# A change to a kernel

A Trainium2 kernel in raw Bass. Each change is traced through the code before it is run; then its result is given, and at the end why.

## The inputs

From the reference program:

~~~python
D_MODEL = 2048
BATCH = 1
SEQ = 256
DEPTH = 1
CHUNK = 64
EPS = 1e-6
NEG_INF = -1e30
D_MIX = D_MODEL
DIFF_WIDTH = D_MIX // 2
GMLP_WIDTH = D_MIX - DIFF_WIDTH
DIFF_HEADS = 8
DIFF_QK_DIM = DIFF_WIDTH // DIFF_HEADS // 2
DIFF_V_DIM = 2 * DIFF_QK_DIM
ROPE_DIMS = DIFF_QK_DIM // 4
ROPE_THETA = 500000.0
Q_BLOCK = 128
GMLP_GROUPS = 8
GMLP_GROUP_CH = GMLP_WIDTH // GMLP_GROUPS
GMLP_LEN = 128
Q_COLS = DIFF_HEADS * 2 * DIFF_QK_DIM
K_COLS = DIFF_HEADS * 2 * DIFF_QK_DIM
V_COLS = DIFF_HEADS * DIFF_V_DIM
U_COLS = GMLP_WIDTH
Z_COLS = GMLP_WIDTH
IN_COLS = Q_COLS + K_COLS + V_COLS + U_COLS + Z_COLS
PEER_HEADS = 8
PEER_N_KEYS = 128
PEER_N_EXPERTS = PEER_N_KEYS * PEER_N_KEYS
PEER_QUERY_DIM = 256
PEER_HALF = PEER_QUERY_DIM // 2
PEER_TOPK = 16
PEER_TOKEN_BLOCK = 128
kernel_name = "hymba_diffattn_gmlp_peer_block"
_drawn_inputs = setup_inputs
def setup_inputs(seed: int = 0) -> dict:
    key = jax.random.key(seed)
    ks = jax.random.split(key, 20)
    f32 = jnp.float32
    nrm = lambda k, shape, s: jax.random.normal(k, shape, f32) * s
    gain = lambda k, shape: 1.0 + 0.02 * jax.random.normal(k, shape, f32)
    return {
        "x": jax.random.normal(ks[0], (BATCH, SEQ, D_MODEL), f32),
        "mix_norm_g": gain(ks[1], (DEPTH, D_MODEL)),
        "w_in": nrm(ks[2], (DEPTH, D_MODEL, IN_COLS), D_MODEL ** -0.5),
        "lambda_q1": nrm(ks[3], (DEPTH, DIFF_QK_DIM), 0.1),
        "lambda_k1": nrm(ks[4], (DEPTH, DIFF_QK_DIM), 0.1),
        "lambda_q2": nrm(ks[5], (DEPTH, DIFF_QK_DIM), 0.1),
        "lambda_k2": nrm(ks[6], (DEPTH, DIFF_QK_DIM), 0.1),
        "subln_g": gain(ks[7], (DEPTH, DIFF_V_DIM)),
        "gmlp_z_norm_g": gain(ks[8], (DEPTH, GMLP_WIDTH)),
        "gmlp_w_s": nrm(ks[9], (DEPTH, GMLP_GROUPS, GMLP_LEN, GMLP_LEN), GMLP_LEN ** -0.5),
        "gmlp_b_s": gain(ks[10], (DEPTH, GMLP_GROUPS, GMLP_LEN)),
        "gmlp_out_g": gain(ks[11], (DEPTH, GMLP_WIDTH)),
        "w_out": nrm(ks[12], (DEPTH, D_MIX, D_MODEL), D_MIX ** -0.5),
        "ffn_norm_g": gain(ks[13], (DEPTH, D_MODEL)),
        "peer_w_q": nrm(ks[14], (DEPTH, D_MODEL, PEER_HEADS * PEER_QUERY_DIM), D_MODEL ** -0.5),
        "peer_sub_keys": nrm(ks[15], (DEPTH, PEER_HEADS, 2, PEER_N_KEYS, PEER_HALF), PEER_HALF ** -0.5),
        "peer_u": nrm(ks[16], (DEPTH, PEER_N_EXPERTS, D_MODEL), D_MODEL ** -0.5),
        "peer_v": nrm(ks[17], (DEPTH, PEER_N_EXPERTS, D_MODEL), 0.3),
        "final_norm_g": gain(ks[18], (D_MODEL,)),
    }
def setup_inputs(seed=0):
    import zlib
    import numpy as np
    out = dict(_drawn_inputs(seed))
    spreads = {}
    factors = {'lambda_q1': 3.294,
     'lambda_q2': 64.0,
     'subln_g': 12.623,
     'gmlp_z_norm_g': 21.557,
     'gmlp_b_s': 18.962,
     'gmlp_out_g': 10.647,
     'ffn_norm_g': 11.407,
     'final_norm_g': 8.046}
    for name, (base, spread) in spreads.items():
        noise = np.random.default_rng([zlib.crc32(name.encode()), seed]).standard_normal(out[name].shape)
        drawn = base * np.exp(spread * noise) if base else spread * noise
        out[name] = __import__('jax').numpy.asarray(drawn.astype(out[name].dtype))
    for name, factor in factors.items():
        out[name] = (out[name] * factor).astype(out[name].dtype)
    return out
~~~

## The kernel

This version passes the check below. Parts that the changes do not touch are left out, as marked.

~~~python
import math
import numpy as np
import concourse.bass as bass
from concourse import mybir
from contextlib import ExitStack
FP32 = mybir.dt.float32
FP32R = mybir.dt.float32r
U32 = mybir.dt.uint32
ALU = mybir.AluOpType
ACT = mybir.ActivationFunctionType
AX = mybir.AxisListType
P = 128
T, D = 256, 2048
TT = T // P
KT = D // P
HALF = D // 2
BANK = 512
HEADS, QK, VD = 8, 64, 128
# ... lines 19 to 23 left out
PH, TOPK, NKEYS = 8, 16, 128
HC = 2 * PH
FLOOR = -3.0e38
NEG = -1e30
UNIT = 1024
N_PROJ, N_OUT, N_WQ = 5 * KT, 2 * KT, 2 * HC
OUT0 = N_PROJ
WQ0 = OUT0 + N_OUT
WQ_END = WQ0 + N_WQ
RAW_SLOTS, HI_SLOTS, LO_SLOTS = 4, 4, 2
# ... lines 34 to 42 stand in the diff
Q_, K_, V_, Z_, U_ = range(5)
COLS = {Z_: 4096, U_: 3072, Q_: 0, K_: 1024, V_: 2048}
ATT0 = 3 * KT
COMBOS = TT * HEADS
# ... lines 47 to 49 left out
PIECES = HC + 2 + PH + 2 * 7 + 1
PLAIN = set(range(HC)) | set(range(HC + 2, HC + 2 + PH))
# ... lines 52 to 57 left out
ROWS_SAVED_AT, ROWS_BACK_AT = 32, 35
TOKB = 4
N_BATCH = ND // TOKB
SPREAD0 = 60
SPREAD_END = SPREAD0 + N_BATCH
FIRST_WEIGHTS_AT = SPREAD_END + 2
def piece_counts():
# ... lines 65 to 67 left out
        counts[j] = n
        plain[j] = n > 0 and all((k + i) % PIECES in PLAIN for i in range(n))
        k += n
    assert k == 2 * PIECES
# ... lines 72 to 80 stand in the diff
W_PAIRS = 3
OUT_ORDER = [(0, 0), (1, 0), (0, 1), (1, 1), (2, 0), (3, 0), (2, 1), (3, 1)]
def by_pool(n):
    return n < N_U and n % 2 == 1 and PLAIN_STEP.get((n - 5) // 2, False)
LOW_COUNT = {n: sum(by_pool(i) == by_pool(n) for i in range(n + 1)) for n in range(N_U)}
LOW_COUNT |= {n: LOW_COUNT[N_U - 2] + 1 + (n - N_U) // 2 + 1 for n in range(N_U, N_U + N_V)}
assert not by_pool(N_U - 2) and not by_pool(N_U - 1)
def gated(j):
    return min(ND, max(0, TOKB * (j + 1 - SPREAD0)))
def hybrid_peer_block(nc, x, w_in, w_out, wq_t, keys_t, u_t, peer_u, peer_v, ws_t, bs_t, gain_t, ffn_gain, z_gain,
                      final_gain, lambdas, rope, out):
    ctx = ExitStack()
    with ctx:
        base = (nc.sbuf_base + 63) // 64 * 64
        def at(name, off, shape, dt=FP32):
            return nc.alloc_sbuf_tensor_at(name, shape, dt, offset=base + off)
        def sem(name):
            return ctx.enter_context(nc.semaphore(name))
        KB = 1024
        store = at("store", 0, [P, NKEYS, ND])
        X = at("X", 0, [P, TT, D])
        GRP = at("GRP", 16 * KB, [P, 5, TT, HALF])
        MIX = at("MIX", 56 * KB, [P, TT, D])
        QT = at("QT", 72 * KB, [P, HEADS, T])
        KTr = at("KTr", 80 * KB, [P, HEADS, T])
        PR = at("PR", 88 * KB, [P, 2, 2, T])
        AM = at("AM", 92 * KB, [P, 2, T])
        AT = at("AT", 94 * KB, [P, 2, P])
# ... lines 109 to 112 left out
        SQX = at("SQX", 88 * KB, [P, TT, D])
        ZG = at("ZG", 184 * KB, [P, HALF])
        WST = at("WST", 192 * KB, [P, GROUPS, P])
# ... lines 116 to 118 left out
        QTQ = at("QTQ", 60 * KB, [P, HC, T])
        CAND = at("CAND", 60 * KB, [P, PH, TOPK, TOPK])
        EQ = at("EQ", 68 * KB, [P, PH, TOPK, TOPK])
        S16 = at("S16", 84 * KB, [P, TT, HC, TOPK])
        I16 = at("I16", 86 * KB, [P, TT, HC, TOPK], U32)
        I16F = at("I16F", 88 * KB, [P, TT, HC, TOPK])
        BEST = at("BEST", 90 * KB, [P, PH, TOPK])
        CI = at("CI", 90 * KB + 512, [P, PH, TOPK], U32)
# ... lines 127 to 139 stand in the diff
        FJ = at("FJ", 8 * KB, [P, HALF])
        OUTB = at("OUTB", 12 * KB, [P, DT, T])
        RAW = at("RAW", 144 * KB, [P, RAW_SLOTS, UNIT])
        LO = at("LO", 160 * KB, [P, LO_SLOTS, UNIT], FP32R)
        RING_RAW = at("RING_RAW", 144 * KB, [P, RING, UNIT])
        RING_LO = at("RING_LO", 144 * KB, [P, RING, UNIT], FP32R)
        V_RAW = at("V_RAW", 128 * KB, [P, V_RING, UNIT])
# ... lines 147 to 161 stand in the diff
        W1 = at("W1", XT0, [P, 2, 2, ND], FP32R)
        W2 = at("W2", XT0 + 16 * ND, [P, 2, 2, ND], FP32R)
        WHL = [W0, W1, W2]
        IDENT = small("IDENT", [P, P])
        IOTA = small("IOTA", [P, NKEYS])
# ... lines 167 to 173 stand in the diff
        LS = small("LS", [P, 2, 2])
        RL = small("RL", [P, 2, 2])
        GM = small("GM", [P, 3, PH])
        TMP = small("TMP", [P, ND])
        DOTS = small("DOTS", [P, 2, NG])
# ... lines 179 to 185 stand in the diff
        x_ready, small_ready = [sem(f"x_ready{i}") for i in range(2)], sem("small_ready")
        late_ready, sq_ready, inv_ready, xs_last = sem("late_ready"), sem("sq_ready"), sem("inv_ready"), sem("xs_last")
        gain_ready, row_scales = sem("gain_ready"), sem("row_scales")
# ... lines 189 to 208 left out
        keys_ready = sem("keys_ready")
# ... lines 210 to 213 left out
        v_ready = [sem(f"v_ready{i}") for i in range(V_RING)]
        top_ready, low_dve, low_pool = sem("top_ready"), sem("low_dve"), sem("low_pool")
        top_used, low_used = sem("top_used"), sem("low_used")
# ... lines 217 to 225 stand in the diff
        out_tr, out_added = sem("out_tr"), sem("out_added")
        scaled, act_scaled, gained = sem("scaled"), sem("act_scaled"), sem("gained")
        fg_ready, fin, stored = sem("fg_ready"), sem("fin"), sem("stored")
        v_view = peer_v.rearrange("(e j) d -> e j d", j=NKEYS)
        def raw_of(n):
            return RING_RAW[:, n % RING, :] if n < N_U else V_RAW[:, V_PLACE[(n - N_U) % V_RING], :]
        def low_of(n):
            return RING_LO[:, n % RING, :] if n < N_U else V_LO[:, V_PLACE[(n - N_U) % V_RING], :]
# ... lines 234 to 237 left out
        def landing(n):
            return ring_ready[n % RING] if n < N_U else v_ready[(n - N_U) % V_RING]
# ... lines 240 to 243 left out
        def _(sp):
# ... lines 245 to 248 left out
            sp.dma_start(X[:, 1, 0:HALF], x[P:T, 0:HALF]).then_inc(x_ready[0], 16)
            for n in range(KT):
                if n == 2:
                    for tt in range(TT):
                        sp.dma_start(X[:, tt, HALF:D], x[tt * P:(tt + 1) * P, HALF:D]).then_inc(x_ready[1], 16)
# ... lines 254 to 270 left out
            for n in range(N_U + N_V):
# ... lines 272 to 275 left out
                elif n < RING:
                    sp.wait_ge(used, WQ_END - RING + n + 1)
                elif v < RING:
                    sp.wait_ge(low_used, n - RING + 1)
                elif v < V_RING:
                    sp.wait_ge(low_used, N_U)
                else:
                    sp.wait_ge(low_used, n - V_RING + 1)
                if n < N_U:
                    j, half = divmod(n, 2)
                    src = u_t[j, :, half * UNIT:(half + 1) * UNIT]
                else:
                    half, j = divmod(v, NKEYS)
# ... lines 289 to 292 left out
            for tt, cols, done, count in stores:
                sp.wait_ge(done, count)
                sp.dma_start(out[tt * P:(tt + 1) * P, cols], X1R[:, tt, cols]).then_inc(stored, 16)
            sp.wait_ge(stored, 16 * len(stores))
        @block.gpsimd
        def _(pool):
            nc.gpsimd.memset(IDENT[:], 0.0).then_inc(consts, 1)
# ... lines 300 to 305 left out
            pool.wait_ge(used, 4)
            pool.dma_start(ROPE[:], rope).then_inc(small_ready, 16)
            pool.dma_start(LAMV[:].rearrange("p a b -> p (a b)"), lambdas.broadcast_to([P, 4 * QK])).then_inc(small_ready, 16)
            pool.wait_ge(used, 10)
            pool.dma_start(WST[:], ws_t).then_inc(late_ready, 16)
            pool.dma_start(BS[:], bs_t).then_inc(late_ready, 16)
            pool.wait_ge(used, 16)
            pool.dma_start(ZG[:], z_gain.broadcast_to([P, HALF])).then_inc(late_ready, 16)
# ... lines 314 to 317 left out
            for n in range(BESIDE0 + 1, BESIDE1, 2):
                pool.wait_ge(hi_ready, n + 1)
                pool.wait_ge(used, n - (LO_SLOTS - 1))
                nc.gpsimd.tensor_tensor(LO[:, n % 2, :], RAW[:, n % 4, :], HI[:, n % 4, :].bitcast(FP32),
                                        ALU.subtract).then_inc(lo_ready[n % 2], 1)
            pool.wait_ge(x1_ready, 8)
            for tt in range(TT):
                pool.dma_start(x1_dram[tt * P:(tt + 1) * P, :], X[:, tt, :]).then_inc(x1_saved, 16)
# ... lines 326 to 346 stand in the diff
                    .then_inc(low_pool, 1)
# ... lines 348 to 358 stand in the diff
                    low(2 * j + 5)
                if j == ROWS_SAVED_AT:
                    pool.wait_ge(spk, 1)
# ... lines 362 to 381 stand in the diff
            assert not late
            pool.wait_ge(fg_ready, 16 * D // BANK)
            for tt in range(TT):
                pool.wait_ge(sums, 6 + tt + 1)
                nc.gpsimd.tensor_tensor(X1R[:, tt, 0:HALF], X1R[:, tt, 0:HALF], FG[:, 0:HALF], ALU.mult).then_inc(gained, 1)
        @block.scalar
        def _(act):
            def hi_part(slot):
                nc.scalar.activation(HI[:, slot, :], RAW[:, slot, :], ACT.Copy).then_inc(hi_ready, 1)
            def hi(n):
                act.wait_ge(raw_ready[n % 4], 16 * (n // RAW_SLOTS + 1))
                if n >= HI_SLOTS:
                    act.wait_ge(used, n - (HI_SLOTS - 1))
                hi_part(n % 4)
            def hi_at(it, per, u):
                act.wait_ge(raw_ready[u % 4], it * (4 * per) + 16 * (u // 4 + 1))
                act.wait_ge(used, it * per + (u - (HI_SLOTS - 1)))
# ... lines 399 to 405 left out
            def root(count, dst):
                act.wait_ge(means, count)
                nc.scalar.activation(dst, dst, ACT.Sqrt).then_inc(roots, 1)
            def transposed_hi(kp, bank, count, gain):
                act.wait_ge(tr_done, count)
                for k in (2 * kp, 2 * kp + 1):
                    src = PS[:, bank, (k % 2) * T:(k % 2 + 1) * T]
                    ins = nc.scalar.activation(xT[:, k, 0, :], src, ACT.Copy, scale=GT[:, gain, k:k + 1])
                ins.then_inc(tr_hi, 1)
            act.dma_start(X[:, 0, 0:HALF], x[0:P, 0:HALF]).then_inc(x_ready[0], 16)
            act.wait_ge(consts, 3)
            nc.scalar.activation(SS[:, 4:5], IDENT[:, 0:1], ACT.Copy).then_inc(warm, 1)
# ... lines 418 to 425 left out
            def copy_out(g):
                act.wait_ge(row_scales, 1)
                for tt in range(TT):
                    for c in range(2):
                        act.wait_ge(used, KT * (g + 1))
# ... lines 431 to 433 left out
            def heads_out(b):
                act.wait_ge(qk_tr, b + 1)
                nc.scalar.activation((QT, KTr)[b // 4][:, 2 * (b % 4):2 * (b % 4) + 2, :],
                                     PS[:, b, :].rearrange("p (a b) -> p a b", a=2), ACT.Copy).then_inc(qk_out, 1)
            def exps(c):
# ... lines 439 to 442 left out
                for m in range(2):
                    ins = nc.scalar.activation(PR[:, c % 2, m, 0:keys], PS[:, m, 0:keys], ACT.Exp,
# ... lines 445 to 523 left out
            nc.scalar.activation(XS[:, 1, HALF:D], X[:, 1, HALF:D], ACT.Copy, scale=SS[:, 9:10]).then_inc(xs_last, 1)
# ... lines 525 to 531 left out
            def top(n):
                act.wait_ge(landing(n), 16 * landings(n))
                if n < HI_SLOTS:
                    act.wait_ge(used, WQ_END - HI_SLOTS + n + 1)
# ... lines 536 to 538 left out
                nc.scalar.activation(HI[:, n % HI_SLOTS, :], raw_of(n), ACT.Copy).then_inc(top_ready, 1)
            def gelu(j):
                act.wait_ge(summed, j + 1)
# ... lines 542 to 545 left out
                if t < ND:
                    nc.scalar.activation(store[:, j, t:ND], TMP[:, t:ND], ACT.Gelu_apprx_tanh)
                nc.scalar.activation(TMP[:, 0:t], TMP[:, 0:t], ACT.Gelu_apprx_tanh).then_inc(gelus, 1)
            def first_scores_out(o):
                tt = TILE_ORDER[o]
                for b in range(4):
                    act.wait_ge(sc_done, 4 * o + b + 1)
                    nc.scalar.activation(SC[:, tt, 4 * b:4 * b + 4, :],
                                         PS[:, 4 + b, :].rearrange("p (a b) -> p a b", b=NKEYS), ACT.Copy).then_inc(sc_out, 1)
            def picks_to_rows(o):
                tt = TILE_ORDER[o]
                act.wait_ge(picks_tr, o + 1)
                rows = S0 if tt else P
                nc.scalar.activation(EG[:, :, tt * P:tt * P + rows],
                                     PS[:, 7 - o, 0:3 * P].rearrange("p (a b) -> p a b", b=P)[:, :, 0:rows], ACT.Copy)                    .then_inc(picks_out, 1)
            def low_half_out(j):
# ... lines 562 to 568 stand in the diff
            def put_gates(b):
                if b == 0:
                    act.wait_ge(spk_saved, 16)
                act.wait_ge(g_mul, b + 1)
                j0, t0 = SPREAD0 + b, b * TOKB
                nc.scalar.activation(store[:, j0:NKEYS, t0:t0 + TOKB],
                                     PS[:, G_BANK + b % 2, 0:TOKB * NKEYS].rearrange("p (t j) -> p j t", t=TOKB)[:, j0:NKEYS, :],
                                     ACT.Copy).then_inc(g_put, 1)
            def weights_hi(q):
                j = 2 * q % NKEYS
                if q >= W_PAIRS:
                    act.wait_ge(low_used, N_U + 2 * (q - W_PAIRS) + 2)
                if 2 * q < NKEYS:
                    act.wait_ge(g_mul, N_BATCH)
                    act.wait_ge(g_done, N_BATCH)
                    if j + 1 >= SPREAD0:
                        act.wait_ge(landed, j + 1 - SPREAD0 + 1)
                if q == 1:
                    act.wait_ge(low_used, N_U - 1)
                nc.scalar.activation(WHL[q % W_PAIRS][:, :, 0, :], store[:, j:j + 2, :], ACT.Copy).then_inc(w_hi, 1)
# ... lines 589 to 609 left out
            for v in range(N_V):
# ... lines 611 to 614 left out
                if v == LAST_DOT:
                    act.wait_ge(dots, 1)
                    nc.scalar.activation(DOTS[:, 0, :], DOTS[:, 0, :], ACT.Gelu_apprx_tanh).then_inc(dots_gelu, 1)
            nc.scalar.activation(GM[:, 2, 0:1], GM[:, 1, 0:1], ACT.Sqrt).then_inc(warm, 1)
            for i in range(DT):
                act.wait_ge(flushed, DT + i + 1)
# ... lines 621 to 641 left out
        def _(dve):
# ... lines 643 to 664 left out
            def transposed_lo(kp, bank, count, gain):
                dve.wait_ge(tr_hi, count)
                for k in (2 * kp, 2 * kp + 1):
                    src = PS[:, bank, (k % 2) * T:(k % 2 + 1) * T]
                    hi_part = xT[:, k, 0, :].bitcast(FP32)
                    ins = v.scalar_tensor_tensor(xT[:, k, 1, :], src, GT[:, gain, k:k + 1], hi_part,
# ... lines 671 to 692 left out
            def rotate(g, tt):
                rows = GRP[:, g, tt, :].rearrange("p (b d) -> p b d", d=QK)
# ... lines 695 to 803 left out
            def residual(g, b):
                tt, c = divmod(b, 2)
                cols = slice(g * UNIT + c * BANK, g * UNIT + (c + 1) * BANK)
# ... lines 807 to 817 left out
            def row_scale(tt, halves):
# ... lines 819 to 821 left out
                for half in range(halves):
                    cols = slice(half * HALF, (half + 1) * HALF)
# ... lines 824 to 861 left out
            def choice(o):
# ... lines 863 to 900 left out
                v.tensor_tensor(gates, gates, GM[:, 1, :].unsqueeze(2).broadcast_to([P, PH, TOPK]), ALU.mult).then_inc(picks, 1)
                if not o:
# ... lines 903 to 906 left out
                    v.tensor_copy(SPK[:, 2, :].bitcast(FP32), ROWS[:, 2]).then_inc(spk, 1)
# ... lines 908 to 915 left out
            def low_pair(v):
                if v >= N_V:
                    return
                n = N_U + v
# ... lines 920 to 928 left out
            def sum_halves(j):
                dve.wait_ge(low_used, 2 * j + 2)
                dve.wait_ge(copied, j + 1)
# ... lines 932 to 939 stand in the diff
                dve.wait_ge(g_done, b)
                v.tensor_tensor(ONE1[:], IOTA[:].unsqueeze(1).broadcast_to([P, TOKB, NKEYS]),
                                EG[:, 0, b * TOKB:(b + 1) * TOKB].unsqueeze(2).broadcast_to([P, TOKB, NKEYS]), ALU.is_equal)
                for i in range(TOKB):
                    t = b * TOKB + i
                    ins = v.tensor_scalar(ONE2[:, 4 * i:4 * i + 4, :], IOTA[:].rearrange("p (q c) -> p q c", q=4),
                                          EG[:, 1, t:t + 1], EG[:, 2, t:t + 1], ALU.is_equal, ALU.mult)
                ins.then_inc(ones, 1)
            def apply_gates(b):
                dve.wait_ge(g_done, b + 1)
                j0, t0 = SPREAD0 + b, b * TOKB
                dve.wait_ge(gelus, j0)
                part = store[:, 0:j0, t0:t0 + TOKB]
                v.tensor_tensor(part, part, PS[:, G_BANK + b % 2, 0:TOKB * NKEYS]
                                .rearrange("p (t j) -> p j t", t=TOKB)[:, 0:j0, :], ALU.mult).then_inc(g_mul, 1)
            def land(j):
                dve.wait_ge(gelus, j + 1)
                dve.wait_ge(g_put, min(N_BATCH, j + 1 - SPREAD0))
                t = gated(j)
                v.tensor_tensor(store[:, j, 0:t], store[:, j, 0:t], TMP[:, 0:t], ALU.mult).then_inc(landed, 1)
            def half_rows(k):
# ... lines 961 to 978 stand in the diff
                j, pair = 2 * q % NKEYS, WHL[q % W_PAIRS]
                v.tensor_tensor(pair[:, :, 1, :], store[:, j:j + 2, :], pair[:, :, 0, :].bitcast(FP32),
                                ALU.subtract).then_inc(w_lo, 1)
# ... lines 982 to 984 left out
            for j in range(NKEYS):
# ... lines 986 to 1003 left out
                if j in HALF_STEPS:
                    half_rows(HALF_STEPS.index(j))
                if j == FIRST_WEIGHTS_AT:
                    weights_lo(0)
            def flush(half, i, dst):
                dve.wait_ge(half_done, DT * half + i + 1)
                v.tensor_reduce(dst[:, i, 0:ND], PS[:, V_BANKS[i], 0:2 * ND].rearrange("p (a t) -> p t a", a=2), AX.X, ALU.add)\
                    .then_inc(flushed, 1)
            for u in range(N_V):
# ... lines 1013 to 1015 left out
                    low_pair(u + 4)
                if u == NKEYS - 1:
                    for i in range(DT):
# ... lines 1019 to 1026 stand in the diff
                        dve.wait_ge(dots_gelu, 1)
                        link(v.tensor_tensor(DOTS[:, 0, :], DOTS[:, 0, :], PK4[:, 2, :].bitcast(FP32), ALU.mult))
                    half_rows(k)
                    if k == 2 * NG - 1:
                        dve.wait_ge(halves, 2 * NG)
                        v.tensor_tensor(DOTS[:, 0, :], DOTS[:, 0, :], DOTS[:, 1, :], ALU.add).then_inc(dots, 1)
            for i in range(DT):
                flush(1, i, OUTB)
            dve.wait_ge(x1_back, 16 * TT * D // BANK)
            def add_out(c, tt, count):
                dve.wait_ge(out_tr, count)
                cols = slice(c * BANK, (c + 1) * BANK)
                v.tensor_tensor(X1R[:, tt, cols], PS[:, V_BANKS[count - 1], :], X1R[:, tt, cols], ALU.add)\
# ... lines 1040 to 1042 left out
            dve.wait_ge(fg_ready, 16 * D // BANK)
# ... lines 1044 to 1050 left out
            def final_scale(tt, cols):
                dve.wait_ge(scaled, tt + 1)
                v.scalar_tensor_tensor(X1R[:, tt, cols], X1R[:, tt, cols], SS[:, 8 + tt:9 + tt], FG[:, cols],
                                       ALU.mult, ALU.mult).then_inc(fin, 1)
# ... lines 1055 to 1062 left out
        def _(pe):
            mm = nc.tensor.matmul
            def transpose_tiles(src, tiles, bank, tt):
                for k in tiles:
                    b = bank + (k - tiles[0]) // 2
                    last = nc.tensor.transpose(PS[:, b, (k % 2) * T + tt * P:(k % 2) * T + (tt + 1) * P],
                                               src[:, tt, k * P:(k + 1) * P], IDENT[:])
                    if tt == TT - 1 and k % 2:
                        last.then_inc(tr_done, 1)
            def row_unit(u, bank, high, low, first, last, low_ready, free=None):
                h, l = HI[:, u % 4, :], LO[:, u % 2, :]
                halves = [slice(c * BANK, (c + 1) * BANK) for c in range(2)]
                for tt in range(TT):
# ... lines 1076 to 1083 left out
                    for c in range(2):
                        ins = mm(banks[c], low(tt), h[:, halves[c]], start=False, stop=last and tt > 0)
# ... lines 1086 to 1090 left out
            def column_unit(u, bank, low_ready, ready=None):
                def tile(kk):
                    return (KT // 2) * (u % 2) + kk, slice(kk * P, (kk + 1) * P)
                def high_part(kk):
                    k, cols = tile(kk)
# ... lines 1096 to 1102 left out
                for kk in range(8):
                    k, cols = tile(kk)
# ... lines 1105 to 1121 left out
            def heads_transposed(b):
                g = (Q_, K_)[b // 4]
                pe.wait_ge(roped, 2 * g + 2)
                for h in (2 * (b % 4), 2 * (b % 4) + 1):
                    for tt in range(TT):
                        last = nc.tensor.transpose(PS[:, b, (h % 2) * T + tt * P:(h % 2) * T + (tt + 1) * P],
                                                   GRP[:, g, tt, h * P:(h + 1) * P], IDENT[:])
                last.then_inc(qk_tr, 1)
            def scores(c):
# ... lines 1131 to 1134 left out
                for m in range(2):
                    half = slice(QK * m, QK * (m + 1))
                    last = mm(PS[:, m, 0:keys], QT[half, h, tt * P:(tt + 1) * P], KTr[half, h, 0:keys],
                              start=True, stop=True)
                last.then_inc(scored, 1)
            def probs_transposed(c):
# ... lines 1141 to 1143 left out
                for kt in range(c // HEADS + 1):
                    last = nc.tensor.transpose(PS[:, 2, kt * P:(kt + 1) * P], AM[:, c % 2, kt * P:(kt + 1) * P], IDENT[:])
                last.then_inc(at_done, 1)
            def times_values(c):
# ... lines 1148 to 1151 left out
                for kt in range(tt + 1):
                    last = mm(PS[:, 3, 0:VD], AT[:, kt, :], GRP[:, V_, kt, h * VD:(h + 1) * VD],
# ... lines 1154 to 1196 left out
            def mix_positions():
                pe.wait_ge(consts, 4)
                pe.wait_ge(evac, 20)
                for tt in range(TT):
                    pe.wait_ge(z_ready, tt + 1)
                    for g in range(GROUPS):
                        last = mm(PS[:, 4 + 2 * tt + g // 4, (g % 4) * P:(g % 4 + 1) * P], WST[:, g, :],
# ... lines 1204 to 1227 left out
            for tt in range(TT):
                for k, n in ((KT - 2, WQ0 - 2), (KT - 1, WQ0 - 1)):
                    for c in range(2):
                        dst, cols = PS[:, 4 + 2 * tt + c, :], slice(c * BANK, (c + 1) * BANK)
                        mm(dst, x_part(k, 0)(tt), HI[:, n % 4, cols], start=False, stop=False)
                        mm(dst, x_part(k, 0)(tt), LO[:, n % 2, cols], start=False, stop=False)
                        ins = mm(dst, x_part(k, 1)(tt), HI[:, n % 4, cols], start=False, stop=k == KT - 1)
# ... lines 1235 to 1255 left out
            def spread(b):
# ... lines 1257 to 1259 left out
                for t in range(TOKB):
                    last = mm(PS[:, G_BANK + b % 2, t * NKEYS:(t + 1) * NKEYS].rearrange("p (q c) -> p q c", q=4),
# ... lines 1262 to 1264 left out
            def picks_transposed(o):
                pe.wait_ge(picks, o + 1)
                for r in range(3):
                    last = nc.tensor.transpose(PS[:, 7 - o, r * P:(r + 1) * P], ROWS[:, r, :], IDENT[:])
                last.then_inc(picks_tr, 1)
            def key_scores(o):
                tt = TILE_ORDER[o]
                if not o:
                    pe.wait_ge(tile_out, HC)
                    pe.wait_ge(keys_ready, 16 * 4)
                for b in range(4):
                    if o:
                        pe.wait_ge(sc_out, b + 1)
                    for c in range(4 * b, 4 * b + 4):
                        last = mm(PS[:, 4 + b, (c % 4) * NKEYS:(c % 4 + 1) * NKEYS], QTQ[:, c, tt * P:(tt + 1) * P],
                                  KEYS[:, c, :], start=True, stop=True)
                    last.then_inc(sc_done, 1)
            def low_wait(n):
                pe.wait_ge(low_pool if by_pool(n) else low_dve, LOW_COUNT[n])
            def score_high(n, kk):
                j, half = divmod(n, 2)
# ... lines 1286 to 1288 left out
            def score_low(n, kk):
                j, half = divmod(n, 2)
# ... lines 1291 to 1293 left out
            for n in range(N_U):
                j = n // 2
                pe.wait_ge(top_ready, n + 1)
                if n % 2 == 0:
                    if j < 2:
                        pe.wait_ge(tile_out, HC - 1 + j)
                    elif j >= S_BANKS:
                        pe.wait_ge(summed, j - S_BANKS + 1)
                for kk in range(DT):
                    ins = score_high(n, kk)
                ins.then_inc(top_used, 1)
                if n:
                    low_wait(n - 1)
                    for kk in range(DT):
                        ins = score_low(n - 1, kk)
                    ins.then_inc(low_used, 1)
# ... lines 1310 to 1314 left out
                if n % 2 and 0 <= j - 1 - SPREAD0 < N_BATCH:
                    spread(j - 1 - SPREAD0)
            low_wait(N_U - 1)
            for kk in range(DT):
                ins = score_low(N_U - 1, kk)
            ins.then_inc(low_used, 1)
            def value_high(v, i):
                return mm(PS[:, V_BANKS[i], 0:2 * ND].rearrange("p (a t) -> p a t", a=2),
                          HI[:, v % HI_SLOTS, i * P:(i + 1) * P], weights_of(v),
                          start=v % NKEYS == 0, stop=False)
# ... lines 1325 to 1330 stand in the diff
            for v in range(N_V):
                half, j = divmod(v, NKEYS)
                pe.wait_ge(top_ready, N_U + v + 1)
                if v % 2 == 0:
                    pe.wait_ge(w_lo, v // 2 + 1)
                for i in range(DT):
                    if v == 0 and V_BANKS[i] < S_BANKS:
                        pe.wait_ge(summed, NKEYS - S_BANKS + 1 + (V_BANKS[i] - NKEYS) % S_BANKS)
                    if v == NKEYS:
                        pe.wait_ge(flushed, i + 1)
                    ins = value_high(v, i)
                ins.then_inc(top_used, 1)
                if j:
                    low_wait(N_U + v - 1)
# ... lines 1345 to 1362 stand in the diff
            for g, (c, tt) in enumerate(OUT_ORDER):
                src, i0 = (OUTA, 4 * c) if c < 2 else (OUTB, 4 * c - DT)
                pe.wait_ge(rows_out, max(g + 1, i0 + 4))
                for i in range(4):
                    last = nc.tensor.transpose(PS[:, V_BANKS[g], i * P:(i + 1) * P], src[:, i0 + i, tt * P:(tt + 1) * P],
                                               IDENT[:])
                last.then_inc(out_tr, 1)
def kernel(**inputs):
# ... lines 1371 to 1374 left out
    ang = np.arange(T, dtype=np.float32)[:, None] * inv[None, :]
# ... lines 1376 to 1403 left out
~~~

## The check

Each version is built for the chip and then run in the instruction-level simulator with its race detector on. The run must end, and the outputs must be finite and agree with the reference within bounds. A version can fail by a data race, a semaphore race, a deadlock, NaN or inf, wrong values, a read of memory that it has not written, or a refusal by the build. The simulator fills memory that was never written with NaN and refuses most reads of bytes that still belong to an earlier tile.

## Change 1, to the kernel above

~~~diff
--- before.py
+++ after.py
@@ -34,9 +34,14 @@
 RING = 6
 V_RING = 10
 V_PLACE = [8, 9, 4, 5, 6, 7, 0, 1, 2, 3]
-NS, ND = 32, 224
-SLOTS, NG = 4, 32
-assert SLOTS * NS == P
+NA, NB_ = 32, 16
+NS = NA + NB_
+ND = T - NS
+GROUPS_A, GROUPS_B = P * NA // P, P * NB_ // P
+NG = GROUPS_A + GROUPS_B
+PICKS = PH * TOPK
+ROW_SLOTS = 3
+TMP_ROWS = 8
 S0 = ND - P
 N_U, N_V = 2 * NKEYS, 2 * NKEYS
 DT = HALF // P
@@ -72,9 +77,14 @@
     return counts, plain
 PIECE_COUNT, PLAIN_STEP = piece_counts()
 HALVES = 4 * NG
-HALF_STEPS = list(range(SPREAD0 + 2, SPREAD_END, 4)) + list(range(SPREAD_END, NKEYS - 2))
-HALF_UNITS = [1 + i * 248 // (HALVES - len(HALF_STEPS)) for i in range(HALVES - len(HALF_STEPS))]
+HALF_STEPS = list(range(40, SPREAD0, 3)) + list(range(SPREAD0, SPREAD_END, 2)) + list(range(SPREAD_END, NKEYS - 3))
+HALF_UNITS = [6 + i * 243 // (HALVES - len(HALF_STEPS)) for i in range(HALVES - len(HALF_STEPS))]
 LAST_DOT = HALF_UNITS[2 * NG - 1 - len(HALF_STEPS)]
+FIRST_B_DOT = HALF_UNITS[2 * GROUPS_A - len(HALF_STEPS)]
+FIRST_B_SUM = HALF_UNITS[2 * NG + 2 * GROUPS_A - len(HALF_STEPS)]
+SEL_A_AT = 2 * NKEYS - 4
+assert 0 < FIRST_B_DOT and LAST_DOT < NKEYS - 1 and FIRST_B_SUM >= NKEYS + 62
+GATHERED = {j: (ROW_SLOTS if j >= ROWS_BACK_AT else 0) + sum(i < j for i in HALF_STEPS) for j in range(NKEYS)}
 S_BANKS = 3
 G_BANK = 3
 V_BANKS = (5, 6, 7, 3, 4, 2, 0, 1)
@@ -127,13 +137,13 @@
         CIA = at("CIA", 91 * KB, [P, PH, TOPK], U32)
         CF = at("CF", 91 * KB + 512, [P, PH, TOPK])
         ROWS = at("ROWS", 92 * KB, [P, 3, PH * TOPK])
-        SPK = at("SPK", 94 * KB, [P, 3, SLOTS * NG], U32)
+        SPK = at("SPK", 94 * KB, [P, 3, PICKS], U32)
         KEYS = at("KEYS", 96 * KB, [P, HC, NKEYS])
         XT0 = 112 * KB
         xT = at("xT", XT0, [P, KT, 2, T], FP32R)
         HOLES = at("HOLES", XT0, [P, 2 * KT, T])[:, :, ND:T]
-        ONE2 = HOLES[:, 16:32, :]
-        TMPL = HOLES[:, 8:8 + ND // 32, :]
+        ONE2 = HOLES[:, 16:32, 0:32]
+        TMPL = HOLES[:, 16 - TMP_ROWS:16, 0:ND // TMP_ROWS]
         OUTA = at("OUTA", XT0 + 8 * KB, [P, DT, T])
         X1R = at("X1R", 20 * KB, [P, TT, D])
         FG = at("FG", 0, [P, D])
@@ -147,15 +157,20 @@
         V_LO = at("V_LO", 128 * KB, [P, V_RING, UNIT], FP32R)
         HI = at("HI", 168 * KB, [P, HI_SLOTS, UNIT], FP32R)
         X4 = at("X4", 184 * KB, [P, D])
+        X8 = at("X8", XT0 + 8 * KB, [P, D])
         ACC4 = at("ACC4", 184 * KB, [P, D])
-        PICKED = at("PICKED", 192 * KB, [P, D])
+        ACC8 = at("ACC8", 40 * KB, [P, D])
+        FGAIN = at("FGAIN", 192 * KB, [P, D])
+        PICKED = [at("PICKED0", 192 * KB, [P, HALF]), at("PICKED1", 196 * KB, [P, HALF]), at("PICKED2", 104 * KB, [P, HALF])]
+        PK4 = at("PK4", 108 * KB, [P, 3, NG], U32)
         off = [200 * KB]
         def small(name, shape, dt=FP32):
             n = 4 * int(np.prod(shape[1:]))
             t = at(name, off[0], shape, dt)
             off[0] += (n + 31) // 32 * 32
             return t
-        SEL = at("SEL", off[0] + 16 * ND, [P, NS])
+        SEL4 = at("SEL4", off[0] + 16 * ND, [P, NA])
+        SEL8 = at("SEL8", off[0] + 16 * ND + 4 * NA, [P, NB_])
         W0 = at("W0", off[0], [P, 2, 2, ND], FP32R)
         EG = small("EG", [P, 3, ND])
         ONE1 = small("ONE1", [P, TOKB, NKEYS])
@@ -167,7 +182,6 @@
         GT = small("GT", [P, 3, KT])
         BS = small("BS", [P, GROUPS])
         SS = small("SS", [P, 12])
-        PK4 = at("PK4", off[0], [P, 3, NG], U32)
         GS = small("GS", [P, 2, 3, TT, GROUPS])
         LAM = small("LAM", [P, 8])
         NB = small("NB", [P, 2, 2])
@@ -179,7 +193,8 @@
         PS = ctx.enter_context(nc.psum_tensor("PS", [P, 8, BANK], FP32))
         x1_dram = nc.dram_tensor("x1_spill", [T, D], FP32).ap()
         xs_dram = nc.dram_tensor("xs_spill", [NS, D], FP32).ap()
-        spk_dram = nc.dram_tensor("spk_spill", [NS, 3, SLOTS * NG], U32).ap()
+        xg_dram = nc.dram_tensor("xg_spill", [NS, D], FP32).ap()
+        spk_dram = nc.dram_tensor("spk_spill", [NS, 3, PICKS], U32).ap()
         raw_ready = [sem(f"raw_ready{i}") for i in range(RAW_SLOTS)]
         hi_ready, used = sem("hi_ready"), sem("used")
         lo_ready = [sem(f"lo_ready{i}") for i in range(LO_SLOTS)]
@@ -217,9 +232,10 @@
         summed, gelus, landed = sem("summed"), sem("gelus"), sem("landed")
         copied = sem("copied")
         ones, g_done, g_mul, g_put = sem("ones"), sem("g_done"), sem("g_mul"), sem("g_put")
-        xs_saved, x4_ready, x4_scaled = sem("xs_saved"), sem("x4_ready"), sem("x4_scaled")
+        xs_saved, fgain_ready, xs_back = sem("xs_saved"), sem("fgain_ready"), sem("xs_back")
+        x4_scaled, xg_saved, x4_ready, x8_ready = sem("x4_scaled"), sem("xg_saved"), sem("x4_ready"), sem("x8_ready")
         spk, spk_saved, spk_back = sem("spk"), sem("spk_saved"), sem("spk_back")
-        row_ready = [sem(f"row_ready{i}") for i in range(2)]
+        row_ready = [sem(f"row_ready{i}") for i in range(ROW_SLOTS)]
         halves, dots, dots_gelu, sel_ready = sem("halves"), sem("dots"), sem("dots_gelu"), sem("sel_ready")
         w_hi, w_lo, half_done, flushed = sem("w_hi"), sem("w_lo"), sem("half_done"), sem("flushed")
         rows_out = sem("rows_out")
@@ -326,21 +342,27 @@
             pool.wait_ge(rows_ready, 5)
             pool.wait_ge(xs_last, 1)
             pool.dma_start(xs_dram, XS[S0:P, TT - 1, :]).then_inc(xs_saved, 16)
-            pool.wait_ge(used, WQ0 + 4)
+            pool.wait_ge(used, WQ0 + 2)
             for half in range(2):
                 cols = slice(half * HALF, (half + 1) * HALF)
-                pool.dma_start(PICKED[:, cols], ffn_gain[:, cols].broadcast_to([P, HALF])).then_inc(x4_ready, 16)
+                pool.dma_start(FGAIN[:, cols], ffn_gain[:, cols].broadcast_to([P, HALF])).then_inc(fgain_ready, 16)
             pool.wait_ge(xs_saved, 16)
-            for s in range(SLOTS):
-                pool.wait_ge(used, WQ0 + 8 + 2 * s)
-                pool.dma_start(X4[s * NS:(s + 1) * NS, :], xs_dram).then_inc(x4_ready, 16)
-            for q in range(4):
-                pool.wait_ge(used, WQ0 + 16 + 2 * q)
-                pool.dma_start(KEYS[:, 4 * q:4 * q + 4, :], keys_t[:, 4 * q:4 * q + 4, :]).then_inc(keys_ready, 16)
-            pool.wait_ge(x4_ready, 16 * (SLOTS + 2))
+            pool.wait_ge(used, WQ0 + 6)
+            pool.dma_start(X4[0:NS, :], xs_dram).then_inc(xs_back, 16)
+            pool.wait_ge(fgain_ready, 16 * 2)
+            pool.wait_ge(xs_back, 16)
             for half in range(2):
                 cols = slice(half * HALF, (half + 1) * HALF)
-                nc.gpsimd.tensor_tensor(X4[:, cols], X4[:, cols], PICKED[:, cols], ALU.mult).then_inc(x4_scaled, 1)
+                nc.gpsimd.tensor_tensor(X4[0:NS, cols], X4[0:NS, cols], FGAIN[0:NS, cols], ALU.mult).then_inc(x4_scaled, 1)
+            pool.wait_ge(x4_scaled, 2)
+            pool.dma_start(xg_dram, X4[0:NS, :]).then_inc(xg_saved, 16)
+            for q in range(4):
+                pool.wait_ge(used, WQ0 + 14 + 2 * q)
+                pool.dma_start(KEYS[:, 4 * q:4 * q + 4, :], keys_t[:, 4 * q:4 * q + 4, :]).then_inc(keys_ready, 16)
+            pool.wait_ge(xg_saved, 16)
+            for r in range(P // NA):
+                pool.wait_ge(used, WQ0 + 22 + 2 * r)
+                pool.dma_start(X4[r * NA:(r + 1) * NA, :], xg_dram[0:NA, :]).then_inc(x4_ready, 16)
             def low(n):
                 pool.wait_ge(top_ready, n + 1)
                 nc.gpsimd.tensor_tensor(low_of(n), raw_of(n), HI[:, n % HI_SLOTS, :].bitcast(FP32), ALU.subtract)\
@@ -348,11 +370,12 @@
             def gather(k):
                 table = peer_u if k < 2 * NG else peer_v
                 g, half = k % (2 * NG) // 2, k % 2
-                if k >= 2:
-                    pool.wait_ge(halves, k - 1)
-                pool.indirect_dma_start(PICKED[:, half * HALF:(half + 1) * HALF], None,
+                if k >= ROW_SLOTS:
+                    pool.wait_ge(halves, k - ROW_SLOTS + 1)
+                pool.indirect_dma_start(PICKED[k % ROW_SLOTS][:], None,
                                         table.rearrange("e (a c) -> (e a) c", a=2),
-                                        bass.IndirectOffsetOnAxis(PK4[:, half, g:g + 1], 0)).then_inc(row_ready[half], 16)
+                                        bass.IndirectOffsetOnAxis(PK4[:, half, g:g + 1], 0))\
+                    .then_inc(row_ready[k % ROW_SLOTS], 16)
             for j in range(NKEYS):
                 if by_pool(2 * j + 5):
                     pool.wait_ge(low_dve, LOW_COUNT[2 * j + 4])
@@ -362,20 +385,28 @@
                     pool.dma_start(spk_dram, SPK[S0:P, :, :]).then_inc(spk_saved, 16)
                 if j == ROWS_BACK_AT:
                     pool.wait_ge(spk_saved, 16)
-                    for s in range(SLOTS):
-                        pool.dma_start(PK4[s * NS:(s + 1) * NS, :, :], spk_dram[:, :, s * NG:(s + 1) * NG])\
-                            .then_inc(spk_back, 16)
-            pool.wait_ge(spk_back, 16 * SLOTS)
-            pool.wait_ge(x4_scaled, 2)
-            for k in range(len(HALF_STEPS) + 2):
+                    for r in range(P // NA):
+                        pool.dma_start(PK4[r * NA:(r + 1) * NA, :, 0:GROUPS_A],
+                                       spk_dram[0:NA, :, r * GROUPS_A:(r + 1) * GROUPS_A]).then_inc(spk_back, 16)
+                    for r in range(P // NB_):
+                        pool.dma_start(PK4[r * NB_:(r + 1) * NB_, :, GROUPS_A:NG],
+                                       spk_dram[NA:NS, :, r * GROUPS_B:(r + 1) * GROUPS_B]).then_inc(spk_back, 16)
+                    pool.wait_ge(spk_back, 16 * (P // NA + P // NB_))
+                for k in range(GATHERED.get(j - 1, 0), GATHERED.get(j, 0)):
+                    gather(k)
+            for k in range(GATHERED[NKEYS - 1], len(HALF_STEPS) + ROW_SLOTS):
                 gather(k)
+            pool.wait_ge(low_used, N_U)
+            pool.wait_ge(summed, NKEYS)
+            for r in range(P // NB_):
+                pool.dma_start(X8[r * NB_:(r + 1) * NB_, :], xg_dram[NA:NS, :]).then_inc(x8_ready, 16)
             late = [(X1R[:, tt, c * BANK:(c + 1) * BANK], x1_dram[tt * P:(tt + 1) * P, c * BANK:(c + 1) * BANK], x1_back)
                     for tt in range(TT) for c in range(D // BANK)]
             late += [(FG[:, c * BANK:(c + 1) * BANK], final_gain[:, c * BANK:(c + 1) * BANK].broadcast_to([P, BANK]), fg_ready)
                      for c in range(D // BANK)]
-            for k in range(len(HALF_STEPS) + 2, HALVES):
+            for k in range(len(HALF_STEPS) + ROW_SLOTS, HALVES):
                 gather(k)
-                if HALF_UNITS[k - 2 - len(HALF_STEPS)] >= NKEYS + 50 and late:
+                if HALF_UNITS[k - ROW_SLOTS - len(HALF_STEPS)] >= NKEYS + 50 and late:
                     pool.wait_ge(low_used, N_U + NKEYS + 44)
                     dst, src, done = late.pop(0)
                     pool.dma_start(dst, src).then_inc(done, 16)
@@ -562,7 +593,7 @@
                 act.wait_ge(low_used, 2 * j + 2)
                 if j:
                     act.wait_ge(summed, j)
-                nc.scalar.activation(TMPL, PS[:, j % S_BANKS, ND:2 * ND].rearrange("p (q c) -> p q c", c=32), ACT.Copy).then_inc(copied, 1)
+                nc.scalar.activation(TMPL, PS[:, j % S_BANKS, ND:2 * ND].rearrange("p (q c) -> p q c", q=TMP_ROWS), ACT.Copy).then_inc(copied, 1)
             def gates_exp(o):
                 act.wait_ge(best_ready, o + 1)
                 nc.scalar.activation(ROWS[:, 2, :], ROWS[:, 2, :], ACT.Exp).then_inc(gexp, 1)
@@ -932,8 +963,8 @@
                 if j > SPREAD0:
                     dve.wait_ge(landed, j - SPREAD0)
                 dst = store[:, j, :] if j < SPREAD0 else TMP[:]
-                v.tensor_tensor(dst.rearrange("p (q c) -> p q c", c=32),
-                                PS[:, j % S_BANKS, 0:ND].rearrange("p (q c) -> p q c", c=32), TMPL, ALU.add).then_inc(summed, 1)
+                v.tensor_tensor(dst.rearrange("p (q c) -> p q c", q=TMP_ROWS),
+                                PS[:, j % S_BANKS, 0:ND].rearrange("p (q c) -> p q c", q=TMP_ROWS), TMPL, ALU.add).then_inc(summed, 1)
             def one_hots(b):
                 if b == 0:
                     dve.wait_ge(picks_out, TT)
@@ -961,18 +992,23 @@
                 half = k % 2
                 g = k % (2 * NG) // 2
                 cols = slice(half * HALF, (half + 1) * HALF)
-                dve.wait_ge(row_ready[half], 16 * (k // 2 + 1))
+                rows = PICKED[k % ROW_SLOTS][:]
+                dve.wait_ge(row_ready[k % ROW_SLOTS], 16 * (k // ROW_SLOTS + 1))
                 if k < 2 * NG:
                     if k == 0:
-                        dve.wait_ge(x4_scaled, 2)
-                    ins = v.tensor_tensor_reduce(PICKED[:, cols], PICKED[:, cols], X4[:, cols], 1.0, 0.0, ALU.mult, ALU.add,
+                        dve.wait_ge(x4_ready, 16 * (P // NA))
+                    if k == 2 * GROUPS_A:
+                        dve.wait_ge(x8_ready, 16 * (P // NB_))
+                    x_rows = X4 if g < GROUPS_A else X8
+                    ins = v.tensor_tensor_reduce(rows, rows, x_rows[:, cols], 1.0, 0.0, ALU.mult, ALU.add,
                                                  DOTS[:, half, g:g + 1])
-                elif g == 0:
-                    ins = v.tensor_scalar(ACC4[:, cols], PICKED[:, cols], DOTS[:, 0, g:g + 1], None, ALU.mult)
                 else:
-                    dve.wait_ge(halves, k - 1)
-                    ins = v.scalar_tensor_tensor(ACC4[:, cols], PICKED[:, cols], DOTS[:, 0, g:g + 1], ACC4[:, cols],
-                                                 ALU.mult, ALU.add)
+                    acc = (ACC4 if g < GROUPS_A else ACC8)[:, cols]
+                    if g in (0, GROUPS_A):
+                        ins = v.tensor_scalar(acc, rows, DOTS[:, 0, g:g + 1], None, ALU.mult)
+                    else:
+                        dve.wait_ge(halves, k - 1)
+                        ins = v.scalar_tensor_tensor(acc, rows, DOTS[:, 0, g:g + 1], acc, ALU.mult, ALU.add)
                 ins.then_inc(halves, 1)
             def weights_lo(q):
                 dve.wait_ge(w_hi, q + 1)
@@ -1019,8 +1055,9 @@
                         flush(0, i, OUTA)
                 if u == 0:
                     dve.wait_ge(ones, N_BATCH)
-                    v.tensor_reduce(SEL[:], IDENT[:].rearrange("p (s t) -> p t s", s=SLOTS), AX.X, ALU.add)\
-                        .then_inc(sel_ready, 1)
+                    for sel, n in ((SEL4, NA), (SEL8, NB_)):
+                        v.tensor_reduce(sel[:], IDENT[:].rearrange("p (s t) -> p t s", t=n), AX.X, ALU.add)\
+                            .then_inc(sel_ready, 1)
                 if u in HALF_UNITS:
                     k = len(HALF_STEPS) + HALF_UNITS.index(u)
                     if k == 2 * NG:
@@ -1325,6 +1362,12 @@
             def value_low(v, i):
                 return mm(PS[:, V_BANKS[i], 0:ND], low_of(N_U + v)[:, i * P:(i + 1) * P],
                           weights_of(v)[:, 0, :], start=False, stop=v % NKEYS == NKEYS - 1)
+            def gathered_out(i, acc, sel, at0, n, last):
+                for h in range(2):
+                    d = (1 - h) * DT + i
+                    c = 2 * ND + h * NS + at0
+                    ins = mm(PS[:, V_BANKS[i], c:c + n], acc[:, d * P:(d + 1) * P], sel[:], start=last, stop=last)
+                return ins
             pe.wait_ge(picks_out, TT)
             pe.wait_ge(g_mul, N_BATCH)
             pe.wait_ge(g_put, N_BATCH)
@@ -1345,18 +1388,19 @@
                     for i in range(DT):
                         ins = value_low(v - 1, i)
                     ins.then_inc(low_used, 1)
+                if v == SEL_A_AT:
+                    pe.wait_ge(sel_ready, 2)
+                    pe.wait_ge(halves, HALVES - 2 * GROUPS_B)
+                    for i in range(DT):
+                        gathered_out(i, ACC4, SEL4, 0, NA, False)
                 if j == NKEYS - 1:
                     low_wait(N_U + v)
                     for i in range(DT):
                         ins = value_low(v, i)
                         if half:
                             if i == 0:
-                                pe.wait_ge(sel_ready, 1)
                                 pe.wait_ge(halves, HALVES)
-                            for h in range(2):
-                                d = (1 - h) * DT + i
-                                ins = mm(PS[:, V_BANKS[i], 2 * ND + h * NS:2 * ND + (h + 1) * NS],
-                                         ACC4[:, d * P:(d + 1) * P], SEL[:], start=True, stop=True)
+                            ins = gathered_out(i, ACC8, SEL8, NA, NB_, True)
                         ins.then_inc(half_done, 1)
                     pe.wait_ge(half_done, DT * (half + 1))
                     pe.sem_inc(low_used, 1)
~~~

### Trace

1. Hunks in order.
   - Constants: NA=32, NB_=16, NS=48, ND=208, S0=80, GROUPS_A=32, GROUPS_B=16, NG=48. New step lists, `SEL_A_AT`, `GATHERED`.
   - SBUF: SPK and TMPL reshaped, ONE2 sliced anew; X8, ACC8, FGAIN, three PICKED, PK4, SEL4 and SEL8 placed.
   - DRAM `xg_spill`; new semaphores; `row_ready` becomes three.
   - Pool: gain, xs and xg round trip, KEYS waits, X4 replication, gather slots, PK4 loads, X8 loads.
   - ACT and DVE: TMPL views, `half_rows`, two selectors.
   - PE: `gathered_out`, with the A part at v=252 and the B part at the end.

2. Lists. HALF_STEPS has 7 (40..58), 26 (60..110) and 13 (112..124) entries, so 46. HALVES=192, which leaves 146 units: the first is 6, the last 6+145*243//146=247, and all are distinct. LAST_DOT is unit 49, at 87. FIRST_B_DOT is unit 18, at 35. FIRST_B_SUM is unit 114, at 195. The assertions ask for 35>0, 87<127 and 195>=190, and hold. N_BATCH=52 and SPREAD_END=112.

3. Addresses. store takes 128*208*4=106496 bytes, exactly 104 KiB. PICKED2 is 104 to 108 KiB, and PK4 takes 576 bytes from 108, below XT0 at 112. W1 and W2 take 3328 bytes each and end at XT0+6656; X8 starts at XT0+8192 and ends at 128 KiB, where V_RAW begins. W0 (3328) plus SEL4 and SEL8 (192) end at 3520, inside EG (2496) plus ONE1 (2048). DOTS grows 128 bytes while EG and TMP shrink 256. Names at 104 to 112 KiB in the omitted lines are not visible; the first writes there come at step 35, after `spk`.

4. Holes. HOLES rows hold 48 floats. ONE2 uses rows 16..31 by 32, giving 4*128 values. TMPL uses rows 8..15 by 26, giving 208. Both users of TMPL split with q=8, so shapes agree. PE reads only token columns below ND of xT in this stage.

5. FGAIN is loaded at `used` WQ0+2 instead of +4. Could it land on something live? Two column units cover all sixteen k tiles, so that count means every xT tile was consumed, and the transposes are past. The pool's multiply waits `fgain_ready` 32 and `xs_back` 16, on partitions 0..47 from partition 0. The result goes to `xg_dram` after `x4_scaled` 2, and X4 is rewritten only after `xg_saved` 16. The highest wait, WQ0+28, is below WQ_END at WQ0+32.

6. Token layout. SPK[80:128] of the second tile is tokens 208..255. PK4 partitions r*32+t take picks r*32..r*32+31 of token t; X4 repeats xg rows 0..31 four times. For B, eight blocks of 16 partitions take 16 picks each and X8 repeats rows 32..47. SEL4[p,t] sums IDENT over s, so it is one where p%32==t; SEL8 likewise with 16. Twelve loads raise `spk_back` to 192, the value waited for.

7. Gather slots. At j=35 the pool issues k=0,1,2. At j=41 it issues k=3 after `halves` 1, which DVE raises at step 40. GATHERED[127]=49 and the later range(49,49) is empty. Gather k waits `halves` k-2, so half k-3 has left slot k%3; DVE waits 16*(k//3+1), and only one DMA per slot is in flight. The last, k=191, uses slot 2 and waits 189. FGAIN's readers finished before gathers overwrite it.

8. Could the X8 loads hang? The pool waits `low_used` 256 and `summed` 128 with gathers through k=48 issued. DVE needs k=45 at step 124 and nothing more before u=6, so both counts arrive. These waits also end xT reads and TMPL use beneath X8. DVE first reads X8 at k=64, u=35, after `x8_ready` 128. OUTA overlays X8, but DVE writes it at u=127, past the last dot at 87.

9. ACT stops at v=87 for `dots`, which DVE raises at u=87. LAST_DOT used to be even (94). LOW_COUNT shows lows paired, so DVE's last pair before u=87 is the one issued near u=86. The lines fixing ACT's lead are left out; the printed lines show no cycle.

10. X1R ends at 36864 bytes, and 44 rows of store now end at 36608. Is row 44 still read when the reload starts? The pool waits `low_used` N_U+172, so value_low(171) is done. PE issues that after value_high(172), which waited `w_lo` 87, so pair q=86 (rows 44 and 45) has been split. Rows through 45 end at 38272: closed.

11. ACC8 (40960..49152) covers rows 49 to 59. Its first write is at u=195, k=160. The pair holding row 59 in the second pass is q=93, needed at v=186; DVE's own weights_lo follows ACT's weights_hi through `w_hi`, and the assertion places the write past DVE's wait on `w_hi` for q=96, which ACT raises behind `low_used` and so behind PE's wait on `w_lo` for q=93. `late` has 12 entries against 39 eligible gathers (units 104..142), so `assert not late` holds.

12. ACC4 replaces X4 at k=96, after A dots end at k=63. k=160 gives g=32, the fresh `tensor_scalar`; k=162 waits `halves` 161, so the add reads a finished k=160. `halves` 160 therefore means ACC4 is complete.

13. PSUM. Columns 416..511 hold h*48+at0. The A matmuls at v=252 use start=False. What do they add to? value_high at v=128 uses start=True, and by the Trainium skill's PSUM page this clears the bits of the whole 2 KiB bank over the written quadrants. Columns from 416 are not written afterwards, so A overwrites stale bytes. Later value matmuls address only columns below 416. For B, value_low(255) into the bank precedes `gathered_out` with start=True; that clears bits, not data, so A's sums and the finished values stay. The second h start likewise leaves the first h's data. Columns 448..463 and 496..511 are B's, so all 96 are filled.

14. PE waits. `sel_ready` 2 matches two increments. ONE1 under the selectors was last read before `g_done` 52, which DVE waited for in apply_gates(51). `halves` 160 comes at u=194 and 192 at u=247, both before PE needs them, and DVE does not wait on the stalled matmuls there.

15. Weighed: nothing printed fails. The riskiest new access is the A matmul with start=False into columns that no start of the value matmuls names; `start=v % NKEYS == 0` at v=128 closes it through the bank-wide clear, and the later B start touches bits only. The remaining doubt lies in omitted lines: ACT's lead at v=87 and the tenants of 104 to 112 KiB. The forecast is a pass.

Verdict before the run: it passes the check (chance of passing: 80 in 100).

### Result

The version passed the check. It also gave the right result on a Trainium2 chip.

## Why change 1 passed

A near version failed with a data race:

~~~text
RaceCondition: Single-core race (core 0)
WRITE(X8_96) without proper synchronization with prior op READ(HOLES_82) which is DVE instruction #1509, but this WRITE is only synchronized with DVE instructions through #1507. The current op is SDMA packets on SWDGE queue 0 (qPoolDynamic) engines 0,1,2,3,4,5,6,7,8,9,10,11,12,13,14,15 (#83 on engine 0).
Prior Instruction I-9639 : DVE TensorTensor wait:S[landed]>=66 out=[dt.float32@TMP_122_set:[[208, 128], [1, 208]]] in=[dt.float32@PS_set:[[4096, 128], [1, 208]], dt.float32@HOLES_82_set+2256:[[8192, 128], [256, 8], [1, 26]]] op=AluOpType.add  update:S[summed]++1
[cut]
~~~

From that version to this one:

~~~diff
--- before.py
+++ after.py
@@ -398,4 +398,5 @@
                 gather(k)
             pool.wait_ge(low_used, N_U)
+            pool.wait_ge(summed, NKEYS)
             for r in range(P // NB_):
                 pool.dma_start(X8[r * NB_:(r + 1) * NB_, :], xg_dram[NA:NS, :]).then_inc(x8_ready, 16)
@@ -1362,9 +1363,9 @@
                 return mm(PS[:, V_BANKS[i], 0:ND], low_of(N_U + v)[:, i * P:(i + 1) * P],
                           weights_of(v)[:, 0, :], start=False, stop=v % NKEYS == NKEYS - 1)
-            def gathered_out(i, acc, sel, at0, n):
+            def gathered_out(i, acc, sel, at0, n, last):
                 for h in range(2):
                     d = (1 - h) * DT + i
                     c = 2 * ND + h * NS + at0
-                    ins = mm(PS[:, V_BANKS[i], c:c + n], acc[:, d * P:(d + 1) * P], sel[:], start=False, stop=True)
+                    ins = mm(PS[:, V_BANKS[i], c:c + n], acc[:, d * P:(d + 1) * P], sel[:], start=last, stop=last)
                 return ins
             pe.wait_ge(picks_out, TT)
@@ -1392,5 +1393,5 @@
                     pe.wait_ge(halves, HALVES - 2 * GROUPS_B)
                     for i in range(DT):
-                        gathered_out(i, ACC4, SEL4, 0, NA)
+                        gathered_out(i, ACC4, SEL4, 0, NA, False)
                 if j == NKEYS - 1:
                     low_wait(N_U + v)
@@ -1400,5 +1401,5 @@
                             if i == 0:
                                 pe.wait_ge(halves, HALVES)
-                            ins = gathered_out(i, ACC8, SEL8, NA, NB_)
+                            ins = gathered_out(i, ACC8, SEL8, NA, NB_, True)
                         ins.then_inc(half_done, 1)
                     pe.wait_ge(half_done, DT * (half + 1))
~~~

The place most exposed is the `X8` load. `X8` starts at `XT0 + 8 * KB` and takes 8 KiB. `TMPL` is rows 8 to 15 of `HOLES`, each 256 floats apart, so it lies inside bytes 8192 to 16384 from `XT0`, the span of `X8`.

`pool.wait_ge(low_used, N_U)` shows that PE has finished its last low matmul of the scores and, through PE's own wait on `summed` at `j` = 127, that the first 125 adds are done. After that, ACT still copies into `TMPL` and DVE still adds it in `sum_halves`. Only `pool.wait_ge(summed, NKEYS)` covers those reads: `summed` rises once per `j`, 128 in all, and each add follows its `copied`.

The near version lacks that line, and its message names the pair: the write to `X8_96` against DVE's read of `HOLES_82_set+2256`. The offset is 8*256 + 208, the first float of `TMPL`. The read waits `S[landed]>=66`, which by `dve.wait_ge(landed, j - SPREAD0)` is `j` = 126, the last add but one, and it updates `S[summed]`. The rule, from code and message: a count raised by PE orders nothing about DVE's later read.

The selector matmuls with `start=last` also hold: `start=v % NKEYS == 0` at `v` = 128 clears the whole bank's bits, so the A part overwrites, and the B part's start clears bits, not data (the Trainium skill's PSUM page).

The trace in hindsight. The forecast was right. Step 8 decided it: it took both pool waits and closed "TMPL use beneath X8", which is the near version's race. Step 1 has a slip: `SPK` is not reshaped, since `SLOTS * NG` and `PICKS` are both 128. Recounted: 46 steps, 146 units ending at 247, 39 eligible gathers, 3520 bytes, columns 416 to 511.

Steps 3 and 9 rested on left-out lines (other tenants of 104 to 112 KiB; ACT's lead at `v` = 87), as did step 11 for where `weights_lo` is called and step 5 for what held 192 to 200 KiB before. The simulator pass and the chip result settle these doubts for this version: the run ended, no race was found, and the chip gave the right result.

To carry over. When a DMA load is placed over a buffer that another engine still reads, check that the wait counts that reader's own completions, or those of an engine that had itself waited for them, not just an earlier stage's: here `summed`, not `low_used`.
